# A change to a kernel

A Trainium2 kernel in Tile. Each change is traced through the code before it is run; then its result is given, and at the end why.

## The inputs

From the reference program:

~~~python
D_MODEL = 1024
BATCH = 1
SEQ = 128
DEPTH = 1
DEC_BATCH = 1
DEC_SEQ = 512
PAST_LEN = 128
GRID_W = 64
Q_BLOCK = 128
ROPE_BASE = 10000.0
NORM_EPS = 1e-6
MASK_VALUE = -1e30
LOG_FLOOR = 1e-30
N_MOD = 6
N_BRANCH = 4
BRANCH_W = 512
D_FF = 4 * D_MODEL
HGRN_HEADS = 4
HGRN_DK = 128
HGRN_DV = 128
HGRN_CHUNK = 32
SWA_HEADS = 8
SWA_KV_HEADS = 2
SWA_HEAD_DIM = 64
SWA_WINDOW = 128
MLA_HEADS = 8
MLA_Q_RANK = 256
MLA_KV_RANK = 128
MLA_NOPE = 64
MLA_ROPE = 32
MLA_V = 64
GQA_HEADS = 8
GQA_KV_HEADS = 2
GQA_HEAD_DIM = 64
D_IN = sum(w for _, w in IN_SPLITS)
kernel_name = 'hybrid_diffusion_prefix_trunk_step'
~~~

The reference program's inputs, by name, type and shape:

~~~text
x_prompt: float32 [1, 128, 1024]
x_sample: float32 [1, 512, 1024]
state_hgrn: float32 [1, 1, 2, 4, 128, 128]
cache_swa_k: float32 [1, 1, 128, 2, 64]
cache_swa_v: float32 [1, 1, 128, 2, 64]
cache_mla_ckv: float32 [1, 1, 128, 128]
cache_mla_kr: float32 [1, 1, 128, 32]
cache_gqa_k: float32 [1, 1, 128, 2, 64]
cache_gqa_v: float32 [1, 1, 128, 2, 64]
c: float32 [1, 1024]
c_ctx: float32 [1024]
w_ada: float32 [1, 1024, 6144]
b_ada: float32 [1, 6144]
norm_mix_pre: float32 [1, 1024]
norm_mix_post: float32 [1, 1024]
norm_mlp_pre: float32 [1, 1024]
norm_mlp_post: float32 [1, 1024]
w_in: float32 [1, 1024, 8608]
hgrn_lb_fwd: float32 [1, 512]
hgrn_lb_bwd: float32 [1, 512]
hgrn_norm: float32 [1, 512]
swa_sink: float32 [1, 8]
mla_q_norm: float32 [1, 256]
mla_kv_norm: float32 [1, 128]
mla_w_uq: float32 [1, 256, 768]
mla_w_ukv: float32 [1, 128, 1024]
gqa_q_norm: float32 [1, 64]
gqa_k_norm: float32 [1, 64]
w_branch: float32 [1, 4, 512, 1024]
w_out: float32 [1, 1024, 1024]
w_mlp_in: float32 [1, 1024, 4096]
w_mlp_out: float32 [1, 4096, 1024]
~~~

## The kernel

This version passes the check below. Parts that the changes do not touch are left out, as marked.

~~~python
from contextlib import ExitStack
import numpy as np
import concourse.bass as bass
import concourse.tile as tile
from concourse import mybir
from concourse._compat import with_exitstack
from concourse.masks import make_identity
F32 = mybir.dt.float32
F32R = mybir.dt.float32r
U8 = mybir.dt.uint8
AF = mybir.ActivationFunctionType
ALU = mybir.AluOpType
AX = mybir.AxisListType
PSUM = bass.MemoryType.PSUM
D = 1024
TS = 512
TP = 128
T = TS + TP
NT = T // 128
HALF = T // 2
DFF = 4096
EPS = 1e-6
LOG_FLOOR = 1e-30
NEG = -1e30
OFF = {}
_o = 0
for _n, _w in (('hq', 512), ('hff', 512), ('hfb', 512), ('hi', 512), ('hg', 512), ('sq', 512), ('sk', 128),
               ('sv', 128), ('mcq', 256), ('mckv', 128), ('mkr', 32), ('gq', 512), ('gk', 128), ('gv', 128),
               ('gates', 4096)):
    OFF[_n] = _o
    _o += _w
LEVELS = (1, 2, 4, 8, 16, 32, 64)
SLOTS = 13
WBUFS = 3
def shape_constants():
    def rope(d):
        nf = d // 4
        inv = np.float32(10000.0) ** (-np.arange(nf, dtype=np.float32) / np.float32(nf))
        t = np.arange(TS)
        ang = np.stack([(t // 64).astype(np.float32)[:, None] * inv, (t % 64).astype(np.float32)[:, None] * inv], 1)
        cos = np.cos(ang)[:, :, None, :].repeat(2, 2)
        sin = np.sin(ang)
        sin = np.stack([sin, -sin], 2)
        both = np.stack([cos.reshape(TS, d), sin.reshape(TS, d)], 1).astype(np.float32)
        return both.reshape(4, 128, 2, d).transpose(1, 0, 2, 3)
    r64, r32 = rope(64), rope(32)
    tables = np.concatenate([r64.reshape(128, -1), r32.reshape(128, -1)], 1)
    i = np.arange(128)
    levels = np.stack([((i[:, None] // (2 * h)) == (i[None] // (2 * h))) & ((i[:, None] // h) != (i[None] // h))
                       for h in LEVELS[:5]], 1)
    prev = np.where(i[None] < i[:, None], np.float32(NEG), np.float32(0))
    nxt = np.where(i[None] > i[:, None], np.float32(NEG), np.float32(0))
    win = np.stack([prev, nxt], 1)
    return (np.ascontiguousarray(tables.astype(np.float32)), np.ascontiguousarray(levels.astype(np.float32)),
            np.ascontiguousarray(win.astype(np.float32)))
@with_exitstack
def trunk(ctx, tc, I, O):
    nc = tc.nc
    V, S, G, PE = nc.vector, nc.scalar, nc.gpsimd, nc.tensor
    dma = nc.sync.dma_start
    cp = ctx.enter_context(tc.tile_pool(name="cp", bufs=1))
    sm = ctx.enter_context(tc.tile_pool(name="sm", bufs=6))
    wp = ctx.enter_context(tc.tile_pool(name="wp", bufs=WBUFS))
    bg = ctx.enter_context(tc.tile_pool(name="bg", bufs=SLOTS))
    tk = ctx.enter_context(tc.tile_pool(name="tk", bufs=4))
    mixers = ExitStack()
    mc = mixers.enter_context(tc.tile_pool(name="mc", bufs=1))
    psm = ctx.enter_context(tc.tile_pool(name="psm", bufs=2, space=PSUM))
    pss = ctx.enter_context(tc.tile_pool(name="pss", bufs=2, space=PSUM))
    pst = ctx.enter_context(tc.tile_pool(name="pst", bufs=2, space=PSUM))
    def mm_tile():
        return psm.tile([128, 512], F32, tag="mm", name="mm")
    def sc_tile():
        return pss.tile([128, 2, 512], F32, tag="sc", name="sc")
    def tp_tile():
        return pst.tile([128, 4, 128], F32, tag="tp", name="tp")
    def pv_tile():
        return pst.tile([128, 512], F32, tag="tp", name="pv")
    def big(dt, *dims, name="g"):
        n = int(np.prod(dims))
        t = bg.tile([128, 2560], dt, tag="g", name=name)[:, 0:n]
        if len(dims) == 1:
            return t
        names = "abcd"[:len(dims)]
        return t.rearrange(f"p ({' '.join(names)}) -> p {' '.join(names)}", **dict(zip(names, dims)))
    def small(n=512, name="tk"):
        return tk.tile([128, 512], F32, tag="tk", name=name)[:, 0:n]
    def f(ap):
        return ap.bitcast(F32)
    def copy_r(eng, out, src):
        if eng is G:
            G.tensor_scalar(out=out, in0=src, scalar1=1.0, scalar2=1.0, op0=ALU.mult, op1=ALU.mult)
        elif eng is S:
            S.activation(out=out, in_=src, func=AF.Copy)
        else:
            V.tensor_copy(out=out, in_=src)
    def rest(out, src, hi):
        V.tensor_tensor(out=out, in0=src, in1=f(hi), op=ALU.subtract)
    ident = cp.tile([128, 128], F32, name="ident")
    make_identity(nc, ident)
    def x_rows(tt):
        return I['x_sample'][0, tt * 128:(tt + 1) * 128, :] if tt < 4 else I['x_prompt'][0]
    vrows = small(128, name="vrows")[0:44]
    for r0, n, ap in ((0, 8, I['c'].rearrange("o (k p) -> (o k) p", p=128)),
                      (8, 8, I['c_ctx'].rearrange("(k p) -> k p", p=128)),
                      (16, 8, I['norm_mix_pre'][0].rearrange("(k p) -> k p", p=128)),
                      (24, 8, I['norm_mlp_pre'][0].rearrange("(k p) -> k p", p=128)),
                      (32, 4, I['hgrn_lb_fwd'][0].rearrange("(k p) -> k p", p=128)),
                      (36, 4, I['hgrn_lb_bwd'][0].rearrange("(k p) -> k p", p=128)),
                      (40, 4, I['hgrn_norm'][0].rearrange("(k p) -> k p", p=128))):
        dma(out=vrows[r0:r0 + n], in_=ap)
    rope_sb = mc.tile([128, 4 * 2 * 64 + 4 * 2 * 32], F32, name="rope_sb")
    lev_sb = mc.tile([128, 5, 128], U8, name="lev_sb")
    win_sb = mc.tile([128, 2, 128], F32, name="win_sb")
# ... lines 115 to 118 left out
    vcol = cp.tile([128, 44], F32, name="vcol")
    V.tensor_copy(out=vcol, in_=vt_ps[:, 0, 0:44])
    lb = cp.tile([128, 8], F32, name="lb")
    lbr = cp.tile([128, 8], F32, name="lbr")
    oml = cp.tile([128, 8], F32, name="oml")
    V.tensor_tensor(out=lbr, in0=vcol[:, 32:40], in1=vcol[:, 32:40], op=ALU.subtract)
    S.activation(out=lb, in_=lbr, func=AF.Exp)
# ... lines 126 to 129 left out
    csig = cp.tile([128, 16], F32, name="csig")
    S.activation(out=csig, in_=vcol[:, 0:16], func=AF.Sigmoid)
    cpad = cp.tile([128, 8, 32], F32, name="cpad")
# ... lines 133 to 136 left out
    ones12 = cp.tile([1, 32], F32, name="ones12")
    V.memset(ones12, 0.0)
    V.memset(ones12[:, 0:2], 1.0)
    pow_half = cp.tile([128, 8], F32, name="pow_half")
    V.memset(pow_half, -0.5)
    def rsqrt_mean(ssq, n, w, out):
        ms = sm.tile([128, 8], F32, tag="ms", name="ms")
        V.tensor_scalar(out=ms[:, 0:n], in0=ssq, scalar1=1.0 / w, scalar2=EPS, op0=ALU.mult, op1=ALU.add)
        G.tensor_tensor(out=out, in0=ms[:, 0:n], in1=pow_half[:, 0:n], op=ALU.pow)
    modcol = cp.tile([128, 6, 8, 2], F32, name="modcol")
    modrow = cp.tile([128, 256], F32, name="modrow")
    def ada(cols, wd, load, ps, put, row):
        def step(k):
            w = load(k)
            for j in range(4):
                PE.matmul(out=ps[32 * j:32 * j + 32, :], lhsT=cpad[:, k, :], rhs=w[:, wd * j:wd * j + wd],
                          start=(k == 0), stop=False, tile_position=(0, 32 * j))
        def last():
            for jj in range(2):
                b = small(name="bada")
                c0 = cols[2 * jj]
                dma(out=b[0:1, 0:2 * wd], in_=I['b_ada'][0:1, c0:c0 + 2 * wd])
                for j in range(2):
                    o = 32 * (2 * jj + j)
                    PE.matmul(out=ps[o:o + 32, :], lhsT=ones12, rhs=b[0:1, wd * j:wd * j + wd], start=False,
                              stop=True, tile_position=(0, o))
            to = small(wd, name="mrow") if row is None else row
            S.activation(out=to, in_=ps, func=AF.Copy)
            if put:
                tp = tp_tile()
# ... lines 167 to 172 left out
    def ada_quarter(q):
        def load(k):
            if k % 4 == 0:
                load.w = big(F32, 4, 512, name="wada")
                for part in range(2):
                    c0 = 1024 * part + 256 * q
                    dma(out=load.w[:, :, 256 * part:256 * part + 256],
                        in_=I['w_ada'][0, k * 128:k * 128 + 512, c0:c0 + 256].rearrange("(k p) c -> p k c", p=128))
            return load.w[:, k % 4]
        ps = tp_tile()[:, 0]
        cols = [1024 * part + 256 * q + 128 * j for part in range(2) for j in range(2)]
        for step in ada(cols, 128, load, ps, [(part, 2 * q + j) for part in range(2) for j in range(2)], None):
            step()
    def ada_part(part, ps, row=None):
        c0 = 1024 * part
        def load(k):
            w = wp.tile([128, 1024], F32, tag="wr", name="wada")
            dma(out=w, in_=I['w_ada'][0, k * 128:k * 128 + 128, c0:c0 + 1024])
            return w
        put = [] if row is not None else [(part, 2 * j) for j in range(4)]
        return ada([c0 + 256 * j for j in range(4)], 256, load, ps, put, row)
    side = []
    def side_steps(n):
        for _ in range(min(n, len(side))):
            side.pop(0)()
    def mcol(which):
        return modcol[:, which]
    def make_scale(s, which, gain_rows, k0, n):
        gain = vcol[:, gain_rows + k0:gain_rows + k0 + n].unsqueeze(2).to_broadcast([128, n, 2])
        V.scalar_tensor_tensor(out=s[:, k0:k0 + n], in0=mcol(which)[:, k0:k0 + n], scalar=1.0, in1=gain, op0=ALU.add,
                               op1=ALU.mult)
    def new_T(n, name):
        his = [big(F32R, 4, T, name=name + "h") for _ in range(n // 4)]
        los = [big(F32R, 4, T, name=name + "l") for _ in range(n // 4)]
        return his, los, [(his[k // 4][:, k % 4], los[k // 4][:, k % 4]) for k in range(n)]
    def to_hT(xn, tt, scale, shift, his, los, k0, n):
        g = 0 if tt < 4 else 1
        tp = tp_tile()[:, 0:n]
        for k in range(n):
            PE.transpose(out=tp[:, k], in_=xn[:, 128 * (k0 + k):128 * (k0 + k) + 128], identity=ident)
        tmp = small(128 * n, name="ht").rearrange("p (k t) -> p k t", k=n)
        for k in range(n):
            kk = k0 + k
            S.activation(out=tmp[:, k], in_=tp[:, k], func=AF.Identity, scale=scale[:, kk, g:g + 1],
                         bias=shift[:, kk, g:g + 1])
        hi, lo = (x[k0 // 4][:, k0 % 4:k0 % 4 + n, 128 * tt:128 * tt + 128] for x in (his, los))
        copy_r(G, hi, tmp)
        rest(lo, tmp, hi)
    def wtile(rows, k0, c0, n, nk):
        raw = wp.tile([128, 1024], F32, tag="wr", name="wr")
        hi = wp.tile([128, 1024], F32R, tag="wh", name="wh")
        lo = wp.tile([128, 1024], F32R, tag="wl", name="wl")
# ... lines 225 to 236 left out
    def plain(w):
        def rows(k0, nk, c0, n):
            yield slice(0, 128), w[k0 * 128:(k0 + nk) * 128, c0:c0 + n].rearrange("(k p) n -> p k n", p=128)
        return rows
    def wgroup(rows, c0, n, k0=0, nk=8):
        per = min(nk, 1024 // (128 if n <= 128 else 256 if n <= 256 else 512))
        out = []
        for k in range(0, nk, per):
            hi, lo = wtile(rows, k0 + k, c0, n, per)
            out += [(hi[:, j], lo[:, j]) for j in range(per)]
        return out
    def t_block(w, m0, X, evac, halves=((0, HALF), (HALF, HALF)), m=128):
        nk = len(w)
        for t0, tn in halves:
            ps = mm_tile()
            for k in range(nk):
                wh, wl = w[k][0][:, m0:m0 + m], w[k][1][:, m0:m0 + m]
                a, b = X[k][0][:, t0:t0 + tn], X[k][1][:, t0:t0 + tn]
                PE.matmul(out=ps[0:m, 0:tn], lhsT=wh, rhs=a, start=(k == 0), stop=False)
                PE.matmul(out=ps[0:m, 0:tn], lhsT=wh, rhs=b, start=False, stop=False)
                PE.matmul(out=ps[0:m, 0:tn], lhsT=wl, rhs=a, start=False, stop=(k == nk - 1))
            evac(ps[0:m, 0:tn], t0, tn)
    def tok_block(w, n, X, tt, ps=None, start=True, stop=True):
        nk = len(w)
        ps = mm_tile() if ps is None else ps
        for k in range(nk):
            a, b = X[k][0][:, 128 * tt:128 * tt + 128], X[k][1][:, 128 * tt:128 * tt + 128]
            PE.matmul(out=ps[:, 0:n], lhsT=a, rhs=w[k][0], start=(start and k == 0), stop=False)
            PE.matmul(out=ps[:, 0:n], lhsT=a, rhs=w[k][1], start=False, stop=False)
            PE.matmul(out=ps[:, 0:n], lhsT=b, rhs=w[k][0], start=False, stop=(stop and k == nk - 1))
        return ps
    def tok_group(rows, c0, n, X, parts=2, ready=lambda part: None):
        a, b, c = sc_tile(), sc_tile(), mm_tile()
        banks = [a[:, 0], a[:, 1], b[:, 0], b[:, 1], c]
        nk = 8 // parts
        for part in range(parts):
            ready(part)
            w = wgroup(rows, c0, n, k0=nk * part, nk=nk)
            for tt in range(NT):
                tok_block(w, n, X[nk * part:nk * part + nk], tt, ps=banks[tt], start=(part == 0), stop=(part == parts - 1))
        return banks
    w_in = plain(I['w_in'][0])
    h_hi, h_lo, hT = new_T(8, "hT")
    xn_all = [big(F32, 2, D, name="xn01"), big(F32, 2, D, name="xn23"), big(F32, 1, D, name="xn4")]
    for tt in range(NT):
        x = xn_all[tt // 2][:, tt % 2]
        dma(out=x, in_=x_rows(tt))
        ssq = sm.tile([128, 1], F32, tag="ssq", name="ssq")
        S.activation(out=sc_tile().rearrange("p a n -> p (a n)"), in_=x, func=AF.Square, accum_out=ssq)
        r = sm.tile([128, 1], F32, tag="rstd", name="rstd")
        rsqrt_mean(ssq, 1, D, r)
        V.tensor_scalar(out=x, in0=x, scalar1=r, scalar2=None, op0=ALU.mult)
    s1 = cp.tile([128, 8, 2], F32, name="s1")
    sh1 = mcol(0)
    hV = big(F32, NT, 512, name="hV")
    def early(q):
        ada_quarter(q)
        make_scale(s1, 1, 16, 2 * q, 2)
        for tt in range(NT):
            to_hT(xn_all[tt // 2][:, tt % 2], tt, s1, sh1, h_hi, h_lo, 2 * q, 2)
    hv_ps = tok_group(w_in, OFF['hi'], 512, hT, 4, early)
    for tt in range(NT):
        S.activation(out=hV[:, tt], in_=hv_ps[tt], func=AF.Copy)
    dma(out=rope_sb, in_=I['k_rope'])
    lev_f = big(F32, 5, 128, name="lev_f")
    dma(out=lev_f, in_=I['k_lev'])
    V.tensor_copy(out=lev_sb, in_=lev_f)
    dma(out=win_sb, in_=I['k_win'])
    sink_b = cp.tile([128, 8], F32, name="sink_b")
    dma(out=sink_b, in_=I['swa_sink'][0].partition_broadcast(128))
    nsink = cp.tile([128, 8], F32, name="nsink")
    V.tensor_scalar(out=nsink, in0=sink_b, scalar1=-1.0, scalar2=None, op0=ALU.mult)
    OT = {}
    def new_o(n):
        OT[n] = new_T(4, "o")[2]
    def o_evac(n, c, t0, src):
        hi, lo = (x[:, t0:t0 + 128] for x in OT[n][c])
        S.activation(out=hi, in_=src, func=AF.Copy)
        rest(lo, src, hi)
    def hgrn_project(hp):
        qa = big(F32, 4, T, name="qA")
        q = qa[:, 0:2]
        w = wgroup(w_in, OFF['hq'] + 256 * hp, 256)
        for m in range(2):
            def ev(ps, t0, tn, m=m):
                S.activation(out=q[:, m, t0:t0 + tn], in_=ps, func=AF.Sigmoid)
                V.tensor_tensor(out=q[:, m, t0:t0 + tn], in0=q[:, m, t0:t0 + tn], in1=ps, op=ALU.mult)
            t_block(w, 128 * m, hT, ev)
        fg = big(F32, 2, 2, T, name="hf")
        kk = big(F32, 2, 2, T, name="hk")
        for d, nm in enumerate(('hff', 'hfb')):
            w = wgroup(w_in, OFF[nm] + 256 * hp, 256)
            for m in range(2):
                col = 4 * d + 2 * hp + m
                def ev(ps, t0, tn, m=m, d=d):
                    S.activation(out=fg[:, d, m, t0:t0 + tn], in_=ps, func=AF.Sigmoid)
                    S.activation(out=kk[:, d, m, t0:t0 + tn], in_=ps, func=AF.Sigmoid, scale=-1.0)
                t_block(w, 128 * m, hT, ev)
                V.tensor_scalar(out=fg[:, d, m], in0=fg[:, d, m], scalar1=oml[:, col:col + 1],
                                scalar2=lb[:, col:col + 1], op0=ALU.mult, op1=ALU.add)
                G.tensor_scalar(out=kk[:, d, m], in0=kk[:, d, m], scalar1=oml[:, col:col + 1], scalar2=1.0,
                                op0=ALU.mult, op1=ALU.mult)
            V.tensor_scalar(out=fg[:, d], in0=fg[:, d], scalar1=LOG_FLOOR, scalar2=None, op0=ALU.max)
        return qa, fg, kk
    def hgrn_core(hp, qa, fg, kk, hV, hG, hx):
        fl = lambda t: t.rearrange("p m t -> p (m t)")
        q = qa[:, 0:2]
        A = fl(qa[:, 2:4]).rearrange("p (i t) -> p i t", t=128)
        QPt = hx.tile([128, 2, 2, T], F32, tag="QP", name="QP")
        QP = [QPt[:, d] for d in range(2)]
        for d in range(2):
            V.tensor_tensor(out=QP[d], in0=q, in1=fg[:, d], op=ALU.mult)
        KR = [kk[:, d] for d in range(2)]
        KS = hx.tile([128, 2048], F32, tag="St", name="KS")[:, 0:2 * T].rearrange("p (m t) -> p m t", m=2)
        G.tensor_tensor(out=KS, in0=KR[0], in1=KR[1], op=ALU.add)
        P = [[fg[:, d, m] for m in range(2)] for d in range(2)]
        for m in range(2):
            sc = sc_tile()
            L = sc.rearrange("p a (b t) -> p (a b) t", t=128)
            for c in range(5):
                PE.matmul(out=L[:, c, :], lhsT=KS[:, m, 128 * c:128 * c + 128], rhs=q[:, m, 128 * c:128 * c + 128],
                          start=True, stop=True)
            V.tensor_tensor(out=A[:, 5 * m:5 * m + 5], in0=L[:, 0:5], in1=ident.unsqueeze(1).to_broadcast([128, 5, 128]),
                            op=ALU.mult)
        for li, h in enumerate(LEVELS):
            nn = T // (2 * h)
            for m in range(2):
                sc = sc_tile()
                L = sc.rearrange("p a (b t) -> p (a b) t", t=128)
                for c in range(5):
                    if h >= 32:
                        for s0 in range(0, 128, h):
                            d = (s0 // h) % 2
                            t0 = s0 + h - 2 * h * d
                            PE.matmul(out=L[s0:s0 + h, c, t0:t0 + h], lhsT=KR[d][:, m, 128 * c + s0:128 * c + s0 + h],
                                      rhs=QP[d][:, m, 128 * c + t0:128 * c + t0 + h], start=True, stop=True,
                                      tile_position=(0, s0))
                        continue
                    for d in range(2):
                        rhs = QP[d][:, m, 128 * c:128 * c + 128].rearrange("p (n a h) -> p n a h", a=2, h=h)[:, :, 1 - d]
                        out = L[:, c].rearrange("p (n a h) -> p n a h", a=2, h=h)[:, :, 1 - d]
                        PE.matmul(out=out, lhsT=KR[d][:, m, 128 * c:128 * c + 128], rhs=rhs, start=True, stop=True)
                for d in range(2):
                    pv = P[d][m].rearrange("p (n a h) -> p n a h", a=2, h=h)[:, :, :, (h - 1) * d]
                    qv = QP[d][:, m].rearrange("p (n a h) -> p n a h", a=2, h=h)
                    kv = KR[d][:, m].rearrange("p (n a h) -> p n a h", a=2, h=h)
                    s, o = 1 - d, d
                    bc = lambda x: x.unsqueeze(2).to_broadcast([128, nn, h])
                    V.tensor_tensor(out=qv[:, :, s], in0=qv[:, :, s], in1=bc(pv[:, :, o]), op=ALU.mult)
                    G.tensor_tensor(out=kv[:, :, o], in0=kv[:, :, o], in1=bc(pv[:, :, s]), op=ALU.mult)
                    V.tensor_tensor(out=pv[:, :, d], in0=pv[:, :, 0], in1=pv[:, :, 1], op=ALU.mult)
                if h < 32:
                    V.copy_predicated(out=A[:, 5 * m:5 * m + 5], mask=lev_sb[:, li:li + 1].to_broadcast([128, 5, 128]),
                                      data=L[:, 0:5])
                    continue
                for s0 in range(0, 128, h):
                    t0 = s0 + h - 2 * h * ((s0 // h) % 2)
                    V.tensor_copy(out=A[s0:s0 + h, 5 * m:5 * m + 5, t0:t0 + h], in_=L[s0:s0 + h, 0:5, t0:t0 + h])
        need = {0: [0, 1, 2, 4], 1: [3, 2, 1, 4]}
        st = hx.tile([128, 4, 4, 128], F32, tag="St", name="St")
        for d in range(2):
            for m in range(2):
                hd = 2 * hp + m
                dma(out=st[:, 2 * d + m, 0], in_=I['state_hgrn'][0, 0, d, hd])
        for d in range(2):
            kt_ps = sc_tile().rearrange("p m (j s) -> p m j s", j=4)
            for m in range(2):
                hd = 2 * hp + m
                for j, c in enumerate(need[d]):
                    PE.transpose(out=kt_ps[:, m, j], in_=KR[d][:, m, 128 * c:128 * c + 128], identity=ident)
                kt = small(name="kt").rearrange("p (j s) -> p j s", j=4)
                S.activation(out=kt, in_=kt_ps[:, m], func=AF.Copy)
                u = pv_tile()
                for j, c in enumerate(need[d]):
                    PE.matmul(out=u[:, 128 * j:128 * j + 128], lhsT=kt[:, j], rhs=hV[:, c, 128 * hd:128 * hd + 128],
                              start=True, stop=True)
                s0 = st[:, 2 * d + m]
                for j in range(3):
                    c = need[d][j]
                    V.scalar_tensor_tensor(out=s0[:, j + 1], in0=s0[:, j], scalar=P[d][m][:, 128 * c + 127 * d:128 * c + 127 * d + 1],
                                           in1=u[:, 128 * j:128 * j + 128], op0=ALU.mult, op1=ALU.add)
                fin = small(128, name="fin")
                S.activation(out=fin, in_=u[:, 384:512], func=AF.Copy)
                dma(out=O['state'][0, 0, d, hd], in_=fin)
        o2 = big(F32R, 2, 2, T, name="o2")
        OT[0] += [(o2[:, 0, m], o2[:, 1, m]) for m in range(2)]
        for c in range(5):
            po = pv_tile()
            for m in range(2):
                hd = 2 * hp + m
                out = po[:, 128 * m:128 * m + 128]
                PE.matmul(out=out, lhsT=A[:, 5 * m + c], rhs=hV[:, c, 128 * hd:128 * hd + 128], start=True,
                          stop=(c == 4))
                if c < 4:
                    PE.matmul(out=out, lhsT=QP[0][:, m, 128 * c:128 * c + 128], rhs=st[:, m, c], start=False, stop=False)
                    PE.matmul(out=out, lhsT=QP[1][:, m, 128 * c:128 * c + 128], rhs=st[:, 2 + m, 3 - c], start=False, stop=True)
            ssq = sm.tile([128, 2], F32, tag="ssq2", name="ssq2")
            on = small(256, name="on").rearrange("p (m v) -> p m v", m=2)
            for m in range(2):
                S.activation(out=on[:, m], in_=po[:, 128 * m:128 * m + 128], func=AF.Square, accum_out=ssq[:, m:m + 1])
            r = sm.tile([128, 2], F32, tag="rs2", name="rs2")
            rsqrt_mean(ssq, 2, 128, r)
            tp = tp_tile()
            for m in range(2):
                hd = 2 * hp + m
                V.scalar_tensor_tensor(out=on[:, m], in0=po[:, 128 * m:128 * m + 128], scalar=r[:, m:m + 1],
                                       in1=hG[:, c, 128 * hd:128 * hd + 128], op0=ALU.mult, op1=ALU.mult)
                PE.transpose(out=tp[:, m], in_=on[:, m], identity=ident)
            for m in range(2):
                hd = 2 * hp + m
                gain = vcol[:, 40 + hd:41 + hd]
                hi, lo = (x[:, 128 * c:128 * c + 128] for x in OT[0][hd])
                S.activation(out=hi, in_=tp[:, m], func=AF.Copy, scale=gain)
                V.scalar_tensor_tensor(out=lo, in0=tp[:, m], scalar=gain, in1=f(hi), op0=ALU.mult, op1=ALU.subtract)
    with tc.tile_pool(name="hx", bufs=1) as hx:
        qfk = hgrn_project(0)
        hG = big(F32, NT, 512, name="hG")
        for c2 in range(2):
            w = wgroup(w_in, OFF['hg'] + 256 * c2, 256)
            for tt in range(NT):
                ps = tok_block(w, 256, hT, tt)
                g = hG[:, tt, 256 * c2:256 * c2 + 256]
                S.activation(out=g, in_=ps[:, 0:256], func=AF.Sigmoid)
                V.tensor_tensor(out=g, in0=g, in1=ps[:, 0:256], op=ALU.mult)
        OT[0] = []
        hgrn_core(0, *qfk, hV, hG, hx)
        qfk = hgrn_project(1)
        hgrn_core(1, *qfk, hV, hG, hx)
    at = mixers.enter_context(tc.tile_pool(name="at", bufs=2))
    def rope(x, n, d, tt, table, out, perm=False):
        cos = table[:, tt, 0].unsqueeze(1).to_broadcast([128, n, d])
        sin = table[:, tt, 1].unsqueeze(1).to_broadcast([128, n, d])
        t2 = small(n * d, name="rt")
        xv = x.rearrange("p (n d) -> p n d", d=d)
        G.tensor_tensor(out=t2.rearrange("p (n d) -> p n d", d=d), in0=xv, in1=sin, op=ALU.mult)
        V.tensor_tensor(out=out.rearrange("p (n d) -> p n d", d=d), in0=xv, in1=cos, op=ALU.mult)
        nf = d // 4
        ov = out.rearrange("p (a h f) -> p a h f", h=2, f=nf)
        tv = t2.rearrange("p (a h f) -> p a h f", h=2, f=nf)
        for h in range(2):
            V.tensor_tensor(out=ov[:, :, h], in0=ov[:, :, h], in1=tv[:, :, 1 - h], op=ALU.add)
    def q_evac(src, Q, hs, t0, tn, scale):
        for a in range(2):
            q_split(src, Q[a][:, hs, t0:t0 + tn], a, scale)
    def q_split(src, Qa, a, scale):
        r, o = slice(64 * a, 64 * a + 64), slice(64 - 64 * a, 128 - 64 * a)
        S.activation(out=Qa[r], in_=src[r], func=AF.Copy, scale=scale)
        V.scalar_tensor_tensor(out=Qa[o], in0=src[r], scalar=scale, in1=f(Qa[r]), op0=ALU.mult, op1=ALU.subtract)
    def k_evac(src, K, k0, kn):
        for a in range(2):
            r, o = slice(64 * a, 64 * a + 64), slice(64 - 64 * a, 128 - 64 * a)
            hi = K[r, a, k0:k0 + kn]
            S.activation(out=hi, in_=src[r], func=AF.Copy)
            copy_r(G, K[o, a, k0:k0 + kn], f(hi))
            rest(K[r, 2, k0:k0 + kn], src[r], hi)
    def unit(n, c, heads, qt, nk, score, pv_mm, sink=False, bands=None):
        negm = sm.tile([128, 2], F32, tag="negm", name="negm")
        den = sm.tile([128, 2], F32, tag="den", name="den")
        rden = sm.tile([128, 2], F32, tag="rden", name="rden")
        Pt = at.tile([128, 2, 640], F32, tag="P", name="P")
        W = nk * 128
        for i in range(2):
# ... lines 499 to 509 left out
            for out, k0, kn in parts:
                score(out, i, k0, kn)
            if bands is not None:
                p0, m0, two = bands
                if two:
# ... lines 515 to 524 left out
            if sink:
                es = sm.tile([128, 1], F32, tag="es", name="es")
# ... lines 527 to 531 left out
        PT = at.tile([128, 5, 2, 128], F32, tag="PT", name="PT")
        for j, kt in enumerate(range(0, nk, 2)):
            kn = min(2, nk - kt)
            tp = tp_tile().rearrange("p (k i) t -> p k i t", i=2)
            for i in range(2):
                for kk in range(kn):
                    PE.transpose(out=tp[:, kk, i], in_=Pt[:, i, 128 * (kt + kk):128 * (kt + kk) + 128], identity=ident)
            if j % 2 == 0:
                S.activation(out=PT[:, kt:kt + kn], in_=tp[:, 0:kn], func=AF.Copy)
            else:
                V.tensor_copy(out=PT[:, kt:kt + kn], in_=tp[:, 0:kn])
        o = pv_tile()
        for kt in range(nk):
            for a in range(2):
                pv_mm(o[64 * a:64 * a + 64, 0:128], a, kt, PT[:, kt, a], kt == 0, kt == nk - 1)
        o_evac(n, c, 128 * qt, o[:, 0:128])
    def gqa_like(n, qn, kn, ck, cv, ok, ov_, norm):
        new_o(n)
        Q = [big(F32R, 4, T, name=f"Q{a}") for a in range(2)]
        K = big(F32R, 3, T + 128, name="K")
        Vt = mc.tile([128, 6, 128], F32, tag="Vt", name="Vt")
        ctxk = small(128, name="ctxk")
        dma(out=ctxk, in_=ck.rearrange("t k d -> t (k d)"))
        dma(out=Vt[:, 0], in_=cv.rearrange("t k d -> t (k d)"))
        def keys_T(src, k0):
            tp = tp_tile()
            PE.transpose(out=tp[:, 0], in_=src, identity=ident)
            k_evac(tp[:, 0], K, k0, 128)
        keys_T(ctxk, 0)
        wk = wgroup(w_in, OFF[kn], 256)
        for tt in range(NT):
            ps = tok_block(wk, 256, hT, tt)
            key0 = 128 * (tt + 1)
            S.activation(out=Vt[:, tt + 1], in_=ps[:, 128:256], func=AF.Copy)
            if tt == 4:
                dma(out=ov_, in_=Vt[:, 5])
            keys_T(prepare(tt, ps, 2, norm and norm[1], ok), key0)
        def q_cols(c0, j2):
            def rows(k0, nk, _, n):
                src = I['w_in'][0, k0 * 128:(k0 + nk) * 128, c0:c0 + 512].rearrange(
                    "(k p) (a j d) -> p k j a d", p=128, a=2, j=4)
                for k in range(nk):
                    for j in range(2):
                        yield (slice(0, 128), k, slice(128 * j, 128 * j + 128)), src[:, k, 2 * j2 + j]
            return rows
        for j2 in range(2):
            wq = wgroup(q_cols(OFF[qn], j2), 0, 256)
            for tt in range(NT):
                ps = tok_block(wq, 256, hT, tt)
                x = prepare(tt, ps, 4, norm and norm[0], None)
                tp = tp_tile()
                for j in range(2):
# ... lines 584 to 586 left out
    def prepare(tt, ps, nh, gain, dram):
        w = nh * 64
        x = small(w, name="tx")
        if gain is not None:
            xv = x.rearrange("p (n d) -> p n d", d=64)
            S.activation(out=x, in_=ps[:, 0:w], func=AF.Square)
            ssq = sm.tile([128, 8], F32, tag="ssq8", name="ssq8")[:, 0:nh]
            V.tensor_reduce(out=ssq, in_=xv, axis=AX.X, op=ALU.add)
            r = sm.tile([128, 8], F32, tag="rs8", name="rs8")[:, 0:nh]
            rsqrt_mean(ssq, nh, 64, r)
            V.tensor_tensor(out=xv, in0=ps[:, 0:w].rearrange("p (n d) -> p n d", d=64),
                            in1=r.unsqueeze(2).to_broadcast([128, nh, 64]), op=ALU.mult)
            V.tensor_tensor(out=xv, in0=xv, in1=gain.unsqueeze(1).to_broadcast([128, nh, 64]), op=ALU.mult)
        else:
            S.activation(out=x, in_=ps[:, 0:w], func=AF.Copy)
        if tt < 4:
            xr = small(w, name="txr")
            rope(x, nh, 64, tt, rope64, xr)
            return xr
        if dram is not None:
            dma(out=dram, in_=x)
        return x
    def qk_mm(out, Qa, Ka, Klo, a):
        r = slice(64 * a, 64 * a + 64)
        PE.matmul(out=out, lhsT=Qa, rhs=Ka, start=True, stop=False)
        PE.matmul(out=out, lhsT=Qa[r], rhs=Klo[r], start=False, stop=True)
    yT = [big(F32, 4, T, name="yT") for _ in range(2)]
    def branch_rows(n, paired):
        w = I['w_branch'][0, n]
        def rows(k0, nk, c0, nn):
            if not paired:
                yield slice(0, 128), w[k0 * 128:(k0 + nk) * 128, c0:c0 + nn].rearrange("(k p) n -> p k n", p=128)
            else:
                for kv in range(2):
                    r0 = kv * 256 + k0 * 64
                    yield slice(64 * kv, 64 * kv + 64), w[r0:r0 + nk * 64, c0:c0 + nn].rearrange("(k p) n -> p k n", p=64)
        return rows
    def gates(n):
        sig = [big(F32, 4, T, name="sig") for _ in range(2)]
        for kk in range(8):
            g = sig[kk // 4]
            def ev(ps, t0, tn):
                S.activation(out=g[:, kk % 4, t0:t0 + tn], in_=ps, func=AF.Copy)
            t_block(wgroup(w_in, OFF['gates'] + n * 1024 + kk * 128, 128), 0, hT, ev)
            if kk % 4 == 3:
                S.activation(out=g, in_=g, func=AF.Sigmoid)
        return sig
    def merge(n, paired, sig, out=None):
        rows = branch_rows(n, paired)
        for c2 in range(4):
            wb = wgroup(rows, c2 * 256, 256, nk=4)
            for m in range(2):
                kk = 2 * c2 + m
                g, y = sig[kk // 4][:, kk % 4], yT[kk // 4][:, kk % 4]
                def ev(ps, t0, tn, kk=kk, g=g, y=y):
                    t = slice(t0, t0 + tn)
                    if n == 0:
                        V.tensor_tensor(out=y[:, t], in0=ps, in1=g[:, t], op=ALU.mult)
                    else:
                        V.tensor_tensor(out=g[:, t], in0=ps, in1=g[:, t], op=ALU.mult)
                        V.tensor_tensor(out=y[:, t], in0=y[:, t], in1=g[:, t], op=ALU.add)
                    if out is not None:
                        hi, lo = out[kk]
                        S.activation(out=hi[:, t], in_=y[:, t], func=AF.Copy)
                        rest(lo[:, t], y[:, t], hi[:, t])
                t_block(wb, 128 * m, OT[n], ev)
    ada_ps = sc_tile()
# ... lines 654 to 659 left out
    def run_gqa(n, Q, K, Vt, tiles, sink, bands):
        for qt in range(5):
            ks = tiles(qt)
            for j in range(4):
                def score(out, a, k0, kn):
                    Qa = Q[a][:, j, 128 * qt:128 * qt + 128]
                    done = 0
                    while done < kn:
                        first = ks[(k0 + done) // 128] * 128 + (k0 + done) % 128
                        step = 128 - (k0 + done) % 128
                        while done + step < kn and ks[(k0 + done + step) // 128] * 128 == first + step:
                            step += 128
                        step = min(step, kn - done)
                        qk_mm(out[:, done:done + step], Qa, K[:, a, first:first + step], K[:, 2, first:first + step], a)
                        done += step
                def pv_mm(out, a, kt, PTa, start, stop):
                    PE.matmul(out=out, lhsT=Vt[:, ks[kt], 64 * a:64 * a + 64], rhs=PTa, start=start, stop=stop)
                unit(n, j, (j, 4 + j), qt, len(ks), score, pv_mm, sink=sink, bands=bands(qt))
    Q, K, Vt = gqa_like(1, 'sq', 'sk', I['cache_swa_k'][0, 0], I['cache_swa_v'][0, 0], O['swa_k'], O['swa_v'], None)
    swa_tiles = lambda qt: [5] if qt == 4 else [0] + [b + 1 for b in range(max(0, qt - 1), min(4, qt + 2))]
    swa_bands = lambda qt: {0: (256, 1, False), 1: (128, 0, True), 2: (128, 0, True), 3: (128, 0, False), 4: None}[qt]
    side_steps(len(side))
    wtile.side = 0
    run_gqa(1, Q, K, Vt, swa_tiles, True, swa_bands)
    merge(1, True, gates(1))
    qg_b = cp.tile([128, 64], F32, name="qg_b")
    kg_b = cp.tile([128, 64], F32, name="kg_b")
    dma(out=qg_b, in_=I['gqa_q_norm'][0].partition_broadcast(128))
    dma(out=kg_b, in_=I['gqa_k_norm'][0].partition_broadcast(128))
    Q, K, Vt = gqa_like(3, 'gq', 'gk', I['cache_gqa_k'][0, 0], I['cache_gqa_v'][0, 0], O['gqa_k'], O['gqa_v'],
                        (qg_b, kg_b))
    full_tiles = lambda qt: [5] if qt == 4 else [0, 1, 2, 3, 4]
    run_gqa(3, Q, K, Vt, full_tiles, False, lambda qt: None)
    merge(3, True, gates(3))
    def mla():
        n = 2
        MS = 96.0 ** -0.5
        qg = small(256, name="mqg")
        kg = small(128, name="mkg")
        dma(out=qg, in_=I['mla_q_norm'][0].partition_broadcast(128))
        dma(out=kg, in_=I['mla_kv_norm'][0].partition_broadcast(128))
        cq = big(F32R, 2, 2, T, name="cq")
        cX = [(cq[:, 0, k], cq[:, 1, k]) for k in range(2)]
        kv3 = big(F32R, 3, T + 128, name="ckv")
        kX = [(kv3[:, 0], kv3[:, 1])]
        KRo = kv3[0:96, 2]
        def ckv_T(src, k0):
            tp = tp_tile()
            PE.transpose(out=tp[:, 0], in_=src, identity=ident)
            hi = kv3[:, 0, k0:k0 + 128]
            S.activation(out=hi, in_=tp[:, 0], func=AF.Copy)
            rest(kv3[:, 1, k0:k0 + 128], tp[:, 0], hi)
        def kr_T(src, k0):
            t = small(96, name="kr3")
            G.tensor_copy(out=t.rearrange("p (a b) -> p a b", a=3), in_=src.unsqueeze(1).to_broadcast([128, 3, 32]))
            tp = tp_tile()
            PE.transpose(out=tp[0:96, 0], in_=t, identity=ident)
            S.activation(out=KRo[0:96, k0:k0 + 128], in_=tp[0:96, 0], func=AF.Copy)
            rest(KRo[64:96, k0:k0 + 128], tp[64:96, 0], KRo[64:96, k0:k0 + 128])
        cc = small(160, name="cc")
        dma(out=cc[:, 0:128], in_=I['cache_mla_ckv'][0, 0])
        dma(out=cc[:, 128:160], in_=I['cache_mla_kr'][0, 0])
# ... lines 722 to 724 left out
        for tt in range(NT):
            ps = banks[tt]
            x = small(name="mtx")
            ssq = sm.tile([128, 2], F32, tag="ssq2", name="ssq2")
            S.activation(out=x[:, 0:256], in_=ps[:, 0:256], func=AF.Square, accum_out=ssq[:, 0:1])
            S.activation(out=x[:, 256:384], in_=ps[:, 256:384], func=AF.Square, accum_out=ssq[:, 1:2])
            r = sm.tile([128, 2], F32, tag="rs2", name="rs2")
            V.tensor_scalar(out=ssq[:, 1:2], in0=ssq[:, 1:2], scalar1=2.0, scalar2=None, op0=ALU.mult)
            rsqrt_mean(ssq, 2, 256, r)
            V.scalar_tensor_tensor(out=x[:, 0:256], in0=ps[:, 0:256], scalar=r[:, 0:1], in1=qg, op0=ALU.mult, op1=ALU.mult)
            V.scalar_tensor_tensor(out=x[:, 256:384], in0=ps[:, 256:384], scalar=r[:, 1:2], in1=kg, op0=ALU.mult, op1=ALU.mult)
            S.activation(out=x[:, 384:416], in_=ps[:, 384:416], func=AF.Copy)
            if tt == 4:
                dma(out=O['mla_ckv'], in_=x[:, 256:384])
# ... lines 739 to 749 left out
            hi = cq[:, 0, :, 128 * tt:128 * tt + 128]
            S.activation(out=hi, in_=tp[:, 0:2], func=AF.Copy)
            rest(cq[:, 1, :, 128 * tt:128 * tt + 128], tp[:, 0:2], hi)
        sig = gates(n)
        wu = {}
        for nm, src, nk, a, b in (('uq', I['mla_w_uq'][0], 2, 64, 32), ('ukv', I['mla_w_ukv'][0], 1, 64, 64)):
            parts = ([], [])
            for k in range(nk):
                raw = wp.tile([128, 1024], F32, tag="wr", name="wr")
                wd = 8 * (a + b)
                dma(out=raw[:, 0:wd], in_=src[k * 128:(k + 1) * 128])
                hi = wp.tile([128, 1024], F32R, tag="wh", name="wh")
                lo = wp.tile([128, 1024], F32R, tag="wl", name="wl")
                rv = raw[:, 0:wd].rearrange("p (h e) -> p h e", h=8)
                for c0, cn, o0 in ((0, a, 0), (a, b, 8 * a)):
# ... lines 765 to 767 left out
                    rest(lv, rv[:, :, c0:c0 + cn], hv)
                parts[0].append((hi[:, 0:8 * a], lo[:, 0:8 * a]))
                parts[1].append((hi[:, 8 * a:8 * (a + b)], lo[:, 8 * a:8 * (a + b)]))
            wu[nm] = parts
        new_o(n)
        qv = big(F32, 2560, name="qv")
        qrs = qv[:, 0:1024].rearrange("p (t c) -> p t c", t=4)
        qrp = small(256, name="qrp")
        qr = [qrs[:, tt] for tt in range(4)] + [qrp]
        for tt in range(NT):
            ps = tok_block(wu['uq'][1], 256, cX, tt)
            if tt < 4:
                x = small(256, name="qtx")
                S.activation(out=x, in_=ps[:, 0:256], func=AF.Copy)
                rope(x, 8, 32, tt, rope32, qr[tt])
            else:
                S.activation(out=qr[tt], in_=ps[:, 0:256], func=AF.Copy)
        mVt = mc.tile([128, 6, 128], F32, tag="Vt", name="mVt")
        Vs = [qv[:, 1024 + 768 * i:1792 + 768 * i].rearrange("p (t c) -> p t c", t=6) for i in range(2)] + [mVt]
        Vs += [Vs[0]]
        for jj in range(4):
            QQ = big(F32R, 4, T, name="mQ")
            Qa, QR = [QQ[:, a] for a in range(2)], [QQ[0:96, 2 + a] for a in range(2)]
            def ev(ps, t0, tn):
                for a in range(2):
                    q_split(ps, Qa[a][:, t0:t0 + tn], a, MS)
            t_block(wu['uq'][0], 128 * jj, cX, ev)
            for t4, tts in ((0, range(4)), (4, range(4, 5))):
# ... lines 796 to 799 left out
                for a in range(2):
                    src = tp[32 * a:32 * a + 32, 0:n4]
                    hi, lo, h2 = (QR[a][32 * r:32 * r + 32, 128 * t4:128 * (t4 + n4)].rearrange("p (i t) -> p i t", t=128)
                                  for r in range(3))
                    S.activation(out=hi, in_=src, func=AF.Copy, scale=MS)
                    V.scalar_tensor_tensor(out=lo, in0=src, scalar=MS, in1=f(hi), op0=ALU.mult, op1=ALU.subtract)
                    copy_r(G, h2, f(hi))
            if jj % 2 == 0:
                wv = [(x[0][:, 128 * jj:128 * jj + 256], x[1][:, 128 * jj:128 * jj + 256]) for x in wu['ukv'][1]]
                for kt in range(6):
                    ps = tok_block(wv, 256, kX, kt)
                    for i in range(2):
                        S.activation(out=Vs[jj + i][:, kt], in_=ps[:, 128 * i:128 * i + 128], func=AF.Copy)
            Vt = Vs[jj]
            K = big(F32R, 3, T + 128, name="mK")
            def ev(ps, t0, tn):
                k_evac(ps, K, t0, tn)
            t_block(wu['ukv'][0], 128 * jj, kX, ev, halves=((0, 384), (384, 384)))
            for qt in range(5):
                ks = full_tiles(qt)
                def score(out, a, k0, kn):
                    t = slice(128 * qt, 128 * qt + 128)
                    b = slice(ks[0] * 128 + k0, ks[0] * 128 + k0 + kn)
                    r = slice(64 * a, 64 * a + 64)
                    PE.matmul(out=out, lhsT=Qa[a][:, t], rhs=K[:, a, b], start=True, stop=False)
                    PE.matmul(out=out, lhsT=Qa[a][r, t], rhs=K[r, 2, b], start=False, stop=False)
                    PE.matmul(out=out, lhsT=QR[a][:, t], rhs=KRo[:, b], start=False, stop=True)
                def pv_mm(out, a, kt, PTa, start, stop):
                    PE.matmul(out=out, lhsT=Vt[:, ks[kt], 64 * a:64 * a + 64], rhs=PTa, start=start, stop=stop)
                unit(n, jj, (0, 1), qt, len(ks), score, pv_mm)
        return sig
    def gate_rows(row, post):
        gpost = big(F32, D, name="gpost")
        dma(out=gpost, in_=post.partition_broadcast(128))
        t = big(F32, 2, D, name="G")
        for g in range(2):
            for jj in range(2):
# ... lines 837 to 843 left out
        return t
    sig = mla()
    G1 = gate_rows(modrow, I['norm_mix_post'][0])
    s2 = cp.tile([128, 8, 2], F32, name="s2")
    sh2 = mcol(3)
    make_scale(s2, 4, 24, 0, 8)
    y_hi, y_lo, yX = new_T(8, "yX")
    merge(2, False, sig, yX)
    mixers.close()
    mx = ctx.enter_context(tc.tile_pool(name="mx", bufs=2))
    def rows_of(tag):
        t = [big(F32, 2, D, name=tag) for _ in range(2)] + [mx.tile([128, 1, D], F32, tag=tag, name=tag, bufs=1)]
        return lambda tt: t[tt // 2][:, tt % 2]
# ... lines 857 to 859 left out
    def finish_half(y, tt, j, Grow, ssq):
        c = slice(512 * j, 512 * j + 512)
        junk = mx.tile([128, 512], F32, tag="junk", name="junk", bufs=1)
        S.activation(out=junk, in_=y[:, c], func=AF.Square, accum_out=ssq[:, j:j + 1])
        V.tensor_tensor(out=y[:, c], in0=y[:, c], in1=Grow[:, 0 if tt < 4 else 1, c], op=ALU.mult)
    def finish(y, ssq, x):
        r = sm.tile([128, 1], F32, tag="rstd", name="rstd")
        V.tensor_tensor(out=r, in0=ssq[:, 0:1], in1=ssq[:, 1:2], op=ALU.add)
        rsqrt_mean(r, 1, D, r)
        for j in range(2):
            c = slice(512 * j, 512 * j + 512)
            V.scalar_tensor_tensor(out=y[:, c], in0=y[:, c], scalar=r, in1=x[:, c], op0=ALU.mult, op1=ALU.add)
    ssqs = cp.tile([128, 2, NT, 2], F32, name="ssqs")
    for j in range(2):
        banks = tok_group(wo, 512 * j, 512, yX)
        for tt in range(NT):
            S.activation(out=x1(tt)[:, 512 * j:512 * j + 512], in_=banks[tt], func=AF.Copy)
            finish_half(x1(tt), tt, j, G1, ssqs[:, 0, tt])
            if j == 1:
                x = mx.tile([128, D], F32, tag="x", name="x", bufs=1)
                dma(out=x, in_=x_rows(tt))
                finish(x1(tt), ssqs[:, 0, tt], x)
                ssq = sm.tile([128, 1], F32, tag="ssq", name="ssq")
                xn = mx.tile([128, D], F32, tag="xn", name="xn")
                S.activation(out=xn, in_=x1(tt), func=AF.Square, accum_out=ssq)
                r = sm.tile([128, 1], F32, tag="rstd", name="rstd")
                rsqrt_mean(ssq, 1, D, r)
                V.tensor_scalar(out=xn, in0=x1(tt), scalar1=r, scalar2=None, op0=ALU.mult)
                for k0 in (0, 4):
                    to_hT(xn, tt, s2, sh2, h_hi, h_lo, k0, 4)
# ... lines 890 to 893 left out
    NQ = 8
    for qd in range(NQ):
# ... lines 896 to 899 left out
        for m in range(4):
            hi, lo = hid[m]
            def ev(ps, t0, tn, hi=hi, lo=lo):
                sq = mx.tile([128, HALF], F32, tag="relu2", name="relu2", bufs=3)
                S.activation(out=sq, in_=ps, func=AF.Relu)
                V.tensor_tensor(out=sq, in0=sq, in1=sq, op=ALU.mult)
                S.activation(out=hi[:, t0:t0 + tn], in_=sq, func=AF.Copy)
                rest(lo[:, t0:t0 + tn], sq, hi[:, t0:t0 + tn])
            t_block(wgroup(w1, qd * 512 + 128 * m, 128), 0, hT, ev)
        for j in range(2):
            w = wgroup(w2, 512 * j, 512, k0=4 * qd, nk=4)
            for tt in range(NT):
                ps = tok_block(w, 512, hid, tt)
                ys = y2(tt)[:, 512 * j:512 * j + 512]
                if qd == 0:
                    S.activation(out=ys, in_=ps, func=AF.Copy)
                else:
                    V.tensor_tensor(out=ys, in0=ps, in1=ys, op=ALU.add)
# ... lines 918 to 925 left out
_OUTS = (('y_prompt', (1, 128, 1024)), ('y_sample', (1, 512, 1024)), ('state', (1, 1, 2, 4, 128, 128)),
         ('swa_k', (128, 128)), ('swa_v', (128, 128)), ('mla_ckv', (128, 128)), ('mla_kr', (128, 32)),
         ('gqa_k', (128, 128)), ('gqa_v', (128, 128)))
_FULL = {'swa_k': (1, 1, 128, 2, 64), 'swa_v': (1, 1, 128, 2, 64), 'mla_ckv': (1, 1, 128, 128),
         'mla_kr': (1, 1, 128, 32), 'gqa_k': (1, 1, 128, 2, 64), 'gqa_v': (1, 1, 128, 2, 64)}
def kernel(**inputs):
# ... lines 932 to 934 left out
    arrays, I = {}, {}
    tables, levels, win = shape_constants()
    for name, a in list(inputs.items()) + [('k_rope', tables), ('k_lev', levels), ('k_win', win)]:
        a = np.ascontiguousarray(a)
        arrays[f"in_{name}"] = a
        I[name] = nc.dram_tensor(f"in_{name}", a.shape, mybir.dt.from_np(a.dtype), kind="ExternalInput").ap()
    O = {name: nc.dram_tensor(f"out_{name}", shape, F32, kind="ExternalOutput").ap() for name, shape in _OUTS}
# ... lines 942 to 946 left out
~~~

## The check

Each version is built for the chip and then run in the instruction-level simulator with its race detector on. The run must end, and the outputs must be finite and agree with the reference within bounds. A version can fail by a data race, a semaphore race, a deadlock, NaN or inf, wrong values, a read of memory that it has not written, or a refusal by the build. The simulator fills memory that was never written with NaN and refuses most reads of bytes that still belong to an earlier tile. Tile gives a tile its slot at its first write; tiles of one tag take their slots in the order in which the code first writes them, while other ready work may be reordered; a deadlock over slots is found when the kernel is built.

## Change 1, to the kernel above

~~~diff
--- before.py
+++ after.py
@@ -30,7 +30,7 @@
     OFF[_n] = _o
     _o += _w
 LEVELS = (1, 2, 4, 8, 16, 32, 64)
-SLOTS = 13
+SLOTS = 10
 WBUFS = 3
 def shape_constants():
     def rope(d):
@@ -62,6 +62,7 @@
     sm = ctx.enter_context(tc.tile_pool(name="sm", bufs=6))
     wp = ctx.enter_context(tc.tile_pool(name="wp", bufs=WBUFS))
     bg = ctx.enter_context(tc.tile_pool(name="bg", bufs=SLOTS))
+    sg = ctx.enter_context(tc.tile_pool(name="sg", bufs=3))
     tk = ctx.enter_context(tc.tile_pool(name="tk", bufs=4))
     mixers = ExitStack()
     mc = mixers.enter_context(tc.tile_pool(name="mc", bufs=1))
@@ -76,9 +77,9 @@
         return pst.tile([128, 4, 128], F32, tag="tp", name="tp")
     def pv_tile():
         return pst.tile([128, 512], F32, tag="tp", name="pv")
-    def big(dt, *dims, name="g"):
+    def big(dt, *dims, name="g", pool=None):
         n = int(np.prod(dims))
-        t = bg.tile([128, 2560], dt, tag="g", name=name)[:, 0:n]
+        t = (pool or bg).tile([128, 2560], dt, tag="g", name=name)[:, 0:n]
         if len(dims) == 1:
             return t
         names = "abcd"[:len(dims)]
@@ -400,12 +401,14 @@
                 dma(out=st[:, 2 * d + m, 0], in_=I['state_hgrn'][0, 0, d, hd])
         for d in range(2):
             kt_ps = sc_tile().rearrange("p m (j s) -> p m j s", j=4)
+            kts = []
             for m in range(2):
-                hd = 2 * hp + m
                 for j, c in enumerate(need[d]):
                     PE.transpose(out=kt_ps[:, m, j], in_=KR[d][:, m, 128 * c:128 * c + 128], identity=ident)
-                kt = small(name="kt").rearrange("p (j s) -> p j s", j=4)
-                S.activation(out=kt, in_=kt_ps[:, m], func=AF.Copy)
+                kts.append(small(name="kt").rearrange("p (j s) -> p j s", j=4))
+                S.activation(out=kts[m], in_=kt_ps[:, m], func=AF.Copy)
+            for m in range(2):
+                hd, kt = 2 * hp + m, kts[m]
                 u = pv_tile()
                 for j, c in enumerate(need[d]):
                     PE.matmul(out=u[:, 128 * j:128 * j + 128], lhsT=kt[:, j], rhs=hV[:, c, 128 * hd:128 * hd + 128],
@@ -418,7 +421,7 @@
                 fin = small(128, name="fin")
                 S.activation(out=fin, in_=u[:, 384:512], func=AF.Copy)
                 dma(out=O['state'][0, 0, d, hd], in_=fin)
-        o2 = big(F32R, 2, 2, T, name="o2")
+        o2 = big(F32R, 2, 2, T, name="o2", pool=sg)
         OT[0] += [(o2[:, 0, m], o2[:, 1, m]) for m in range(2)]
         for c in range(5):
             po = pv_tile()
@@ -622,7 +625,7 @@
                     yield slice(64 * kv, 64 * kv + 64), w[r0:r0 + nk * 64, c0:c0 + nn].rearrange("(k p) n -> p k n", p=64)
         return rows
     def gates(n):
-        sig = [big(F32, 4, T, name="sig") for _ in range(2)]
+        sig = [big(F32, 4, T, name="sig", pool=sg) for _ in range(2)]
         for kk in range(8):
             g = sig[kk // 4]
             def ev(ps, t0, tn):
~~~

### Trace

1. Hunks in diff order.
   - `SLOTS = 10`: pool `bg`, tag "g", drops from 13 slots to 10.
   - New pool `sg`, `bufs=3`, opened after `bg`.
   - `big(..., pool=None)` draws its `[128, 2560]` tile from `(pool or bg)`, tag "g" in either pool.
   - `hgrn_core`: two loops over `m`. The first fills `kts[0]` and `kts[1]` (tag "tk", 4 slots) from `kt_ps`; the second does `u` (tag "tp"), the `st` chain and `fin` (tag "tk").
   - `o2` moves to `sg`.
   - Both `sig` tiles of `gates` move to `sg`.

2. Space. A slot is 2560 × 4 = 10240 bytes per partition. Before: 13 × 10240 = 133120 bytes. After: 10 × 10240 + 3 × 10240 = 133120. SBUF growth is zero, so no space refusal comes from this change. The 13 slots, however, are no longer interchangeable: ten serve `bg` and three serve `sg`.

3. Is every `sg` call in scope and typed properly? `sg` is assigned in `trunk` before `hgrn_core` or `gates` is called. `o2` is F32R and `sig` is F32, both of 4 bytes, and the slot takes the largest size, which is equal for both. The name side is settled.

4. The `kt` reorder. Take hp=0, d=0. For m=0, four transposes write `kt_ps[:, 0, 0..3]`, and `S.activation(out=kts[m], in_=kt_ps[:, m], ...)` writes `kts[0]`; m=1 does the same in the other half, `kt_ps[:, 1]`, with `kts[1]`. Then `hd, kt = 2 * hp + m, kts[m]` restores both names before use: hd=0 with `kts[0]`, hd=1 with `kts[1]`. For hp=1, d=1 the heads are 2 and 3, so `state[0,0,1,2]` and `state[0,0,1,3]` are still the targets. The first write order in "tk" becomes kt, kt, fin, fin per d. Could four "tk" slots block? The second d's `kts[0]` takes the first d's `kts[0]` slot, which is released by the four `u` matmuls, and those need nothing later. For "tp", `u` is read by the `V.scalar_tensor_tensor` chain and by `fin`, then freed. No cycle arises here.

5. `bg` through the HGRN part. At the start, `xn01`, `xn23`, `xn4` hold 3, `wada` rotates, and `h_hi`/`h_lo` take 4 over the quarters, so at most 7 plus one `wada` are required. Then `hT` 4 + `hV` 1 + `lev_f` 1 = 6. In `hgrn_project(0)`: `qa`, `fg`, `kk` make 4 + 1 + 3 = 8, and `hG` makes 9. `hgrn_core(0)` takes `o2` from `sg`. `hgrn_project(1)` takes the tenth slot and reuses two slots of hp=0 after their last reads in core 0. The need is 9 of 10, and it fits.

6. `sg` over the first merge. `o2` of hp=0 occupies slot 1 of `sg`, and `o2` of hp=1 occupies slot 2; both are kept by `OT[0] += [...]`. Who reads them last? `merge` runs `t_block(wb, 128 * m, OT[n], ev)`, whose `X[k]` for k=0..3 covers heads 0 to 3, so every one of its eight blocks reads both `o2` tiles. The `merge(0, ...)` call is in left-out lines 654 to 659; its arguments are not guessed at. Still, `if n == 0:` in `merge` is the only printed first write of `yT`, and `gates` is the only printed maker of `sig`; `gates` is defined after both HGRN cores have run.

7. Suppose `gates(0)` precedes `merge(0)`, as the signature `merge(n, paired, sig, ...)` implies. kk=0 first writes `sig[0]`: slot 3 of `sg`. kk=4 first writes `sig[1]`: a fourth live tile in three slots. It must await the release of one of these three, the earliest being `sig[0]`, which depends on merge's block kk=3. That matmul's `mm_tile()` comes after the `gates` tiles in tag "mm" (2 slots), whose evacuation at kk=4 is exactly the blocked write. Merge also needs `sig[1]` from kk=4 on. The wait closes on itself. Only the call is unseen, so a second place is checked that rests on printed lines.

8. `bg` in the windowed branch. `gqa_like(1, ...)` calls `new_o(n)`, which is `new_T(4, "o")`: 4 // 4 = 1 hi tile and 1 lo tile, 2 in all, first written in `o_evac`. It also makes `Q` (2 tiles) and `K` (1). Live at the first `unit` of `run_gqa(1, ...)`:
   - `h_hi`, `h_lo`: 4. They are read later by `gates(1)` through `t_block(..., 0, hT, ev)`, and written again at the end by `to_hT(xn, tt, s2, sh2, h_hi, h_lo, k0, 4)`.
   - `yT`: 2, first written in the n=0 merge and read in `V.tensor_tensor(out=y[:, t], in0=y[:, t], ...)` of `merge(1, ...)`.
   - `Q[0]`, `Q[1]`, `K`: 3. `k_evac` and the Q evacuation write them; part of that loop is left out, but `score` reads `Q[a]` and `K` for all `qt` 0..4.
   - `OT[1]` hi and lo: 2.
   The total is 4 + 2 + 3 + 2 = 11, against 10 slots.

9. First trip by hand. At qt=0, j=0, `o_evac(1, 0, 0, o[:, 0:128])`: `S.activation(out=hi, ...)` takes slot 10. Then `rest(lo, src, hi)` first writes the lo tile and needs an eleventh. Can any of the ten be released? `Q` and `K` are last read by the unit qt=4, j=3. Reaching it takes 20 units, each with its `pv_tile` in tag "tp" of 2 slots; the first `o` cannot be freed because `rest` reads it. At most one further "tp" slot circulates, and the next unit's `o_evac` needs that same unwritten lo tile. `hT` and `yT` wait for `gates(1)` and `merge(1)`, later still. `OT[1]` hi is read by `merge(1)`. No release is reachable. With 13 shared slots, the same point held 11, so there was room.

10. Could `hT` or `yT` be absent at that point? If `yT` were not yet written, the sum would be 9, but then merge n=0 would not have run first and `merge(1)` would read `yT` unwritten. Printed order puts `yT = [...]` and the left-out lines before `run_gqa(1, ...)`. The count of 11 holds.

11. Further on, `mla` is worse: `hT` 4, `yT` 2, `cq`, `ckv`, `qv` 3, `mQ` 1, `mK` 1, `o` 2 = 13 in `bg`, again above 10.

12. Weighing. The `kt` split is sound, and the byte total is unchanged. The fault is the partition of slots: `sg` needs 4 at the first merge with 3 available (first met, one call unseen), and `bg` needs 11 with 10 at the first `o_evac` of branch 1 (independent of reordering, since same-tag tiles are first written in code order). Each is a circular wait over slots, which is found when the kernel is built. Stale reads or NaN are not reached first. The forecast is a deadlock.

Verdict before the run: it deadlocks (chance of passing: 3 in 100).

### Result

The version deadlocked.

~~~text
DeadlockException: Deadlock detected!
Tile Vt_6058 (needed by I-6061, InstDMACopy from kernel.py::558) is waiting for a slot of tag 'Vt' (without tag= or offset=, a tile's tag is its name) of pool 'mc' (bufs=1); all of that tag's slots are held by Vt_3638.
Tile sig_2760 (needed by I-3088, InstActivation from kernel.py::632) is waiting for a slot of tag 'g' of pool 'sg' (bufs=3); all of that tag's slots are held by o2_1771, o2_2635, sig_2759.
Tile mm_3133 (needed by I-3134, InstMatmult from kernel.py::256) is waiting for a slot of tag 'mm' (without tag= or offset=, a tile's tag is its name) of pool 'psm' (bufs=2); all of that tag's slots are held by mm_3063, mm_3089.
Tile wh_3327 (needed by I-3353, InstTensorScalarPtr from kernel.py::93) is waiting for a slot of tag 'wh' (without tag= or offset=, a tile's tag is its name) of pool 'wp' (bufs=3); all of that tag's slots are held by wh_3116, wh_3186, wh_3256.
Tile wada_3489 (needed by I-3490, InstDMACopy from kernel.py::191) is waiting for a slot of tag 'wr' of pool 'wp' (bufs=3); all of that tag's slots are held by wr_3326, wr_3411, wr_3485.
If the tiles on a line above must be live at the same time, raise bufs= for their tag or give some of them another tag.
  line 945, in kernel: with tile.TileContext(nc, schedule_with_timeline_sim=True) as tc:
~~~

## Trying a fix

Step 7 found it: sig_2760, wanted by I-3088 at line 632, is the fourth live tile; o2_1771, o2_2635 and sig_2759 hold all three `sg` slots. Step 8's 11 against 10 must go too. Thirteen slots allow only eleven in `bg`, two in `sg`, so `o2` returns to `bg`.

~~~diff
--- before.py
+++ after.py
@@ -31,5 +31,5 @@
     _o += _w
 LEVELS = (1, 2, 4, 8, 16, 32, 64)
-SLOTS = 10
+SLOTS = 11
 WBUFS = 3
 def shape_constants():
@@ -63,5 +63,5 @@
     wp = ctx.enter_context(tc.tile_pool(name="wp", bufs=WBUFS))
     bg = ctx.enter_context(tc.tile_pool(name="bg", bufs=SLOTS))
-    sg = ctx.enter_context(tc.tile_pool(name="sg", bufs=3))
+    sg = ctx.enter_context(tc.tile_pool(name="sg", bufs=2))
     tk = ctx.enter_context(tc.tile_pool(name="tk", bufs=4))
     mixers = ExitStack()
@@ -422,5 +422,5 @@
                 S.activation(out=fin, in_=u[:, 384:512], func=AF.Copy)
                 dma(out=O['state'][0, 0, d, hd], in_=fin)
-        o2 = big(F32R, 2, 2, T, name="o2", pool=sg)
+        o2 = big(F32R, 2, 2, T, name="o2")
         OT[0] += [(o2[:, 0, m], o2[:, 1, m]) for m in range(2)]
         for c in range(5):
~~~

Each `sig` pair ends with its merge, so two slots serve. `bg` peaks at exactly 11: in the second HGRN core (`hT` 4, `hV`, `hG`, three working tiles, two `o2`) and in each GQA branch. After `gates(2)`, `mla` needs 9, likely without `hT`, since 13 shared slots could not have kept it. The MLP likely needs 11; its left-out lines are the main risk. Space stays at 133120 bytes and the `kt` split is kept. Chance of passing: 87 in 100.

The patched version passed the check.

The run confirms that the check passes with eleven `bg` and two `sg` slots; the patched version was not run on a chip. The patch cures the fault; it gives up `o2` in `sg` and the split into ten and three slots. `SLOTS = 11` was not tested alone. The forecast's "three working tiles, two `o2`" overcounts: `KR` and `P` are last read before the second `o2` is written, so that core peaks at 10. The `mla` and MLP counts guess at left-out lines.

## Why change 1 failed

Deciding rule, from the failing run's message: a tile waits while all slots of its tag and pool are held. That a cycle of such waits stops the build is stated by the check. Before the change one pool of 13 slots protected these lines: at the first merge hT 4, `o2` 2, `sig` 2 and `yT` 2 take 10. The byte total never changed; the split of the slots did.

On a chip. The build stops while the instructions are being ordered, so no program exists and nothing reaches a chip.

The trace in hindsight. Step 7 decided it. It leaned on the left-out `merge(0, ...)` call; the result bears it out by naming exactly its four `sg` tiles.

Step 11 is false: "`hT` 4 ... = 13 in `bg`, again above 10". With two `sig` tiles the passing kernel would then need 15 of 13. So hT is released after `gates(2)`, likely because left-out lines rebind `h_hi`, `h_lo`; 9 remain in `bg`. Step 8's "written again at the end by" is doubtful likewise, yet `gates(1)` keeps hT live there.

The second fault of steps 8 and 9, 11 tiles in 10 slots at the first `o_evac`, recounts correctly, but no run showed it. The patched version has exactly 11 slots there.

To carry over. When one slot pool is split into two, even with the byte total unchanged, count the live tiles of each new pool at every point where old tiles await their last reader while new ones are first written. Test each count against the passing kernel's slots before relying on it.
